# A change to a kernel

A Trainium2 kernel in raw Bass. Each change is traced through the code before it is run; then its result is given, and at the end why.

## The inputs

From the reference program:

~~~python
D_MODEL = 1024
BATCH = 1
SEQ = 256
DEPTH = 2
N_HEADS = 16
HEAD_DIM = D_MODEL // N_HEADS
N_MIXERS = 2
GRID_W = 64
NA_ROWS = 8
NA_COLS = 16
DIL_GROUPS = ((128, 1), (512, 4), (2048, 16))
N_GROUPS = len(DIL_GROUPS)
BAND_BLOCK = 128
D_FF = -(-8 * D_MODEL // (3 * 256)) * 256
RMS_EPS = 1e-6
NEG_INF = -1e30
N_A_LAYERS = (DEPTH + 1) // 2
N_B_LAYERS = DEPTH // 2
MEM_LEN = 256
EPS = 1e-6
N_NORMS = 8
D_FF_2 = 2816
RW_HEADS = 8
RW_HEAD_DIM = 64
RW_WIDTH = RW_HEADS * RW_HEAD_DIM
RW_DECAY_RANK = 64
RW_AAA_RANK = 64
RW_GATE_RANK = 128
RW_LN_EPS = 64e-5
RW_SIZES = (RW_WIDTH, RW_WIDTH, RW_WIDTH, RW_DECAY_RANK, RW_AAA_RANK, RW_GATE_RANK)
RW_IN = 3 * RW_WIDTH + RW_DECAY_RANK + RW_AAA_RANK + RW_GATE_RANK
RT_HEADS = 4
RT_KEY_DIM = 128
RT_VAL_DIM = 128
RT_WIDTH = RT_HEADS * RT_VAL_DIM
RT_CHUNK = 128
RT_ROPE_BASE = 10000.0
RT_SIZES = (RT_HEADS * RT_KEY_DIM, RT_HEADS * RT_KEY_DIM, RT_WIDTH, RT_WIDTH)
RT_IN = 2 * RT_HEADS * RT_KEY_DIM + 2 * RT_WIDTH
def setup_inputs(seed=0):
    out = dict(first_inputs(seed))
    for name, value in second_inputs(seed + 1).items():
        if name != "x":
            out[name + "_2"] = value
    return out
def setup_inputs(seed=0):
    import zlib
    import numpy as np
    out = dict(_drawn_inputs(seed))
    spreads = {}
    factors = {'mem_norm_g_2': 3.376,
     'rw_w2_2': 3.726,
     'rw_a0_2': 3.626,
     'rw_k_k_2': 2.827,
     'rw_ln_g_2': 6.831,
     'rw_ln_b_2': 6.542,
     'rt_gn_g_2': 6.495,
     'rt_gn_b_2': 6.355,
     'dsa_q_norm_g_2': 6.546,
     'dsa_kv_norm_g_2': 8.0,
     'sc_conv_b_2': 55.553}
    for name, (base, spread) in spreads.items():
        noise = np.random.default_rng([zlib.crc32(name.encode()), seed]).standard_normal(out[name].shape)
        drawn = base * np.exp(spread * noise) if base else spread * noise
        out[name] = __import__('jax').numpy.asarray(drawn.astype(out[name].dtype))
    for name, factor in factors.items():
        out[name] = (out[name] * factor).astype(out[name].dtype)
    return out
~~~

## The kernel

This version passes the check below. Parts that the changes do not touch are left out, as marked.

~~~python
from contextlib import ExitStack
import numpy as np
import concourse.bass as bass
from concourse import mybir
P = 128
D = 1024
T = 256
KT = D // P
FF = 2816
FT = FF // P
CHUNK = 2048
HEADS, HD = 16, 64
EPS = 1e-6
# ... lines 14 to 19 left out
STAGES = (
# ... lines 21 to 29 left out
NV = 0
# ... lines 31 to 49 left out
def small_parts(w):
    two = lambda a: a.reshape(2, P, 512).transpose(1, 0, 2).reshape(P, 1024)
    return {"wa2": np.concatenate([w["rw_w2_2"][0], w["rw_a2_2"][0]], axis=0), "g2": w["rw_g2_2"][0],
            "uq": two(w["dsa_w_uq_2"][0].reshape(256, 512)), "qi": two(w["dsa_w_qi_2"][0].reshape(256, 512)),
            "uk": w["dsa_w_uk_2"][0].reshape(4, P, P).transpose(1, 0, 2).reshape(P, 512),
            "uv": w["dsa_w_uv_2"][0].transpose(1, 0, 2).reshape(P, 512)}
def proj_chunks(kind):
    return {"na": 12, "ffn": FT, "dil": 36, "rwrt": 15, "xa": 6, "dsa": 9}[kind]
def out_tiles(kind):
# ... lines 59 to 65 stand in the diff
            return ctx.enter_context(nc.sbuf_tensor(name, shape, dt))
        sems = {}
# ... lines 68 to 71 left out
        NORM = {"sq": KT, "hi": KT, "lo": KT, "st": 1, "mv": 1, "rs": 1, "bc": 1, "rb": 1}
# ... lines 73 to 76 left out
        def shares(tag, group, adds):
            for n, by in adds.items():
                base[tag, n] = (f"{group}_{n}", count.get((group, n), 0))
                count[group, n] = base[tag, n][1] + by
        for s_, (kind_, _) in enumerate(stages):
# ... lines 82 to 88 stand in the diff
            return sem(base[tag, n][0] if (tag, n) in base else f"{tag}_{n}")
        def at(tag, n, value):
            return sg(tag, n), value + (base[tag, n][1] if (tag, n) in base else 0)
        xT = sb("xT", [P, KT, T])
        xh = sb("xh", [P, KT, T], F32R)
# ... lines 94 to 96 left out
        wlo = sb("wlo", [P, 3, CHUNK], F32R)
        vecs = sb("vecs", [P, NV])
        cst = sb("cst", [P, 3 * 128 + 16])
        rB = sb("rB", [P, T])
        rP = sb("rP", [P, T])
# ... lines 102 to 107 stand in the diff
        ar_at = -(-nc.sbuf_base // 64) * 64
        AR = nc.alloc_sbuf_tensor_at("AR", [P, 2 * FT, T], F32R, offset=ar_at)
        FS = (nc.sbuf_usable_end - ar_at - 16 * T * 4) // 4 // 16 * 16
        F0 = nc.alloc_sbuf_tensor_at("F0", [P, FS], F32, offset=ar_at + 16 * T * 4)
# ... lines 112 to 115 left out
        acc = [ctx.enter_context(nc.psum_tensor(f"acc{i}", [P, 512], F32)) for i in range(4)]
        pj = [ctx.enter_context(nc.psum_tensor(f"pj{i}", [P, 512], F32)) for i in range(3)]
        mb = ctx.enter_context(nc.psum_tensor("mb", [P, 512], F32))
        def v(name, k):
            return vecs[:, VCOL[name] + k:VCOL[name] + k + 1]
# ... lines 121 to 123 left out
        def arena():
            at = [0]
            def take(*shape):
                n = int(np.prod(shape))
                a = F0[:, at[0]:at[0] + n]
                at[0] += n
                assert at[0] <= FS, (at[0], FS)
                if len(shape) == 2:
                    a = a.rearrange("p (a b) -> p a b", b=shape[1])
                elif len(shape) == 3:
                    a = a.rearrange("p (a b c) -> p a b c", b=shape[1], c=shape[2])
                elif len(shape) == 4:
                    a = a.rearrange("p (a b c d) -> p a b c d", b=shape[1], c=shape[2], d=shape[3])
                return a
# ... lines 138 to 142 left out
        pj_free = sem("pj_free")
# ... lines 144 to 149 left out
        def chunk_loop(eng, w, n, body, peel=0, is_proj=False, last=False):
            g0, p0 = w.g, w.p
            for c in range(peel):
                body(c, g0 + c, (g0 + c) % 3, (g0 + c) // 3, p0 + c, (p0 + c) % 3)
            rest = n - peel
            q = max(0, (rest - 3) // 3) if last else rest // 3
            c0 = peel
            if q > 1:
                with eng.Fori(0, q) as i:
                    for j in range(3):
                        s = c0 + j
                        body(i * 3 + s, i * 3 + (g0 + s), (g0 + s) % 3, i + (g0 + s) // 3,
                             i * 3 + (p0 + s), (p0 + s) % 3)
                c0 += 3 * q
            for c in range(c0, n):
                body(c, g0 + c, (g0 + c) % 3, (g0 + c) // 3, p0 + c, (p0 + c) % 3)
            w.g += n
            if is_proj:
                w.p += n
        def mm3(o, slot, b, k_hi, k_lo, first, last, inc=None):
# ... lines 170 to 179 left out
        mid_tile = []
        split_tag = []
        def tile_fm(bank, half, slot, hs=xh, ls=xl, off=0, lofs=0):
# ... lines 183 to 185 left out
                    nc.tensor.wait_ge(*at(first_of, "lo", k + 1))
# ... lines 187 to 191 left out
        def pair_tm(bank, slot, hs=xh, ls=xl, off=0, lofs=0):
# ... lines 193 to 220 left out
        def act_hi(act, g, gs, it, c):
            if isinstance(g, int) and g + 3 >= NCH:
                return
            act.wait_ge(w_used, g + 1)
            act.wait_ge(w_raw[gs], (it + 2) * 16)
            nc.scalar.activation(whi[:, gs, :], raw[:, gs, :], ACT.Copy).then_inc(w_hi, 1)
        def dve_lo(dve, g, gs):
            if isinstance(g, int) and g + 3 >= NCH:
                return
# ... lines 230 to 237 stand in the diff
        SQ = F0[:, SQoff:SQoff + KT * T].rearrange("p (k t) -> p k t", t=T)
        def perm_view(a):
# ... lines 240 to 242 left out
        def stat_pe(pe, tag, k, src):
            pe.wait_ge(*at(tag, "sq", k + 1))
# ... lines 245 to 247 left out
            if k == KT - 1:
                x.then_inc(sg(tag, "st"), 1)
        def stats_pe(pe, tag, src=None):
            for k in range(KT):
                stat_pe(pe, tag, k, SQ if src is None else src)
        def stats_dve(dve, tag, half=1.0):
            dve.wait_ge(*at(tag, "st", 1))
            nc.vector.tensor_scalar(nt[:, 0:2], mb[:, 510:512], 1.0 / (D * half * half), EPS / (half * half),
                                    ALU.mult, ALU.add).then_inc(sg(tag, "mv"), 1)
        def stats_pool(gp, tag, rs):
            gp.wait_ge(*at(tag, "mv", 1))
            nc.gpsimd.tensor_tensor(rs, nt[:, 0:2], power[:, 0:2], ALU.pow).then_inc(sg(tag, "rs"), 1)
        def bcast_pe(pe, tag, rs):
            pe.wait_ge(*at(tag, "rs", 1))
            for t in range(2):
                last = nc.tensor.matmul(mb[:, t * P:(t + 1) * P], rs[:, t:t + 1].to_broadcast([P, P]), ident,
                                        start=True, stop=True)
            last.then_inc(sg(tag, "bc"), 1)
        def bcast_dve(dve, tag, dst):
            dve.wait_ge(*at(tag, "bc", 1))
            nc.vector.tensor_copy(dst, mb[:, 0:T]).then_inc(sg(tag, "rb"), 1)
            dve.wait_ge(*at(tag, "rb", 1))
        def pre_act(act, tag, gain, perm):
            for k in range(KT):
                if tag != "s0pre":
                    act.wait_ge(*at(tag, "x", k + 1))
                src = xT[:, k, :]
                nc.scalar.activation(SQ[:, k, :] if not perm else perm_view(SQ[:, k, :]),
                                     src if not perm else natural(src), ACT.Square).then_inc(sg(tag, "sq"), 1)
                nc.scalar.activation(xh[:, k, :] if not perm else perm_view(xh[:, k, :]),
                                     src if not perm else natural(src), ACT.Copy,
                                     scale=v(gain, k)).then_inc(sg(tag, "hi"), 1)
        def pre_lo(dve, tag, gain, perm, k):
# ... lines 281 to 283 left out
            nc.vector.scalar_tensor_tensor(f(xl[:, k, :]), n(xT[:, k, :]), v(gain, k), f(xh[:, k, :].bitcast(F32)),
                                           ALU.mult, ALU.subtract).then_inc(sg(tag, "lo"), 1)
# ... lines 286 to 299 left out
        def post_act(act, w, tag):
            for b in range(4):
# ... lines 302 to 305 left out
                nc.scalar.activation(SQ[:, 2 * b:2 * b + 2, :].rearrange("p k t -> p (k t)"), acc[b][:, :],
                                     ACT.Square).then_inc(sg(tag, "sq"), 2)
            act_phase(act, w, 1)
        def post_dve(dve, w, tag, gain, half, nxt):
            stats_dve(dve, tag, half)
            bcast_dve(dve, tag, rB[:, :])
            for k in range(KT):
# ... lines 313 to 315 left out
                nc.vector.tensor_tensor(xT[:, k, :], xT[:, k, :], tmp, ALU.add).then_inc(sg(nxt[0], "x"), 1)
                if nxt[1] and k > 0:
                    pre_lo(dve, nxt[0], nxt[1], nxt[2], k - 1)
            if nxt[1]:
# ... lines 320 to 326 stand in the diff
                pe.wait_ge(w_lo, g + 1)
                pe.wait_ge(*at(tag, ready, nk))
                for n in range(8):
                    for kk in range(2):
                        x = mm3(acc[n // 2][:, (n % 2) * T:(n % 2 + 1) * T], gs, kk * 8 + n, AR[:, k0 + kk, :],
                                AR[:, lo_at + k0 + kk, :], False, kk == 1)
                    if n == 7:
                        x.then_inc(w_used, 1)
                    elif n % 2:
                        x.then_inc(sg(post, "ob"), 1)
                    if n % 2 and n > 1:
                        stat_pe(pe, post, n - 3, SQ)
                        stat_pe(pe, post, n - 2, SQ)
                stat_pe(pe, post, 6, SQ)
                stat_pe(pe, post, 7, SQ)
                bcast_pe(pe, post, rsc[:, 0:2])
            def body(c, g, gs, it, p, ps):
                if isinstance(c, int) and c == nk // 2 - 1:
                    last_chunk(g)
                    return
                pe.wait_ge(w_lo, g + 1)
                for kk in range(2):
                    pe.wait_ge(*at(tag, ready, c * 2 + kk + 1))
                    for n in range(8):
                        if isinstance(c, int):
                            kt = 2 * c + kk
                            ah, al = AR[:, kt, :], AR[:, lo_at + kt, :]
                            first = kt == 0 and n % 2 == 0
                        else:
                            ah = AR[:, bass.ds(c * 2 + kk, 1), :]
                            al = AR[:, bass.ds(c * 2 + (kk + lo_at), 1), :]
# ... lines 358 to 367 stand in the diff
                pe.wait_ge(pj_free, p + 1)
                j = c % 3 if isinstance(c, int) else None
                tiles(c, (gs - w.g) % 3, pj[ps], gs).then_inc(w_used, 1)
                if after_chunk:
                    after_chunk.pop(0)()
            chunk_loop(pe, w, n, body, peel=min(n, len(after_chunk)), is_proj=True)
        def pair_pe(pe, w):
            tag = split_tag.pop()
            for c in range(2):
                pe.wait_ge(w_lo, w.g + c + 1)
                pe.wait_ge(pj_free, w.p + c + 1)
            for k in range(KT):
                pe.wait_ge(*at(tag, "lo", k + 1))
# ... lines 381 to 390 left out
        def attn_pe(pe, tag, units, u0, deep=2, after=lambda i: None):
            def scores(u, U):
                if u >= 2:
                    pe.wait_ge(*at(tag, "sm", u - 1))
                if "ready" in U:
                    pe.wait_ge(pj_free, 3 + U["ready"])
# ... lines 397 to 399 left out
                last.then_inc(sg(tag, "s"), 1)
# ... lines 401 to 426 left out
        def attn_dve(dve, tag, units, u0, finish, after=lambda i: None, busy=()):
# ... lines 428 to 454 left out
        def attn_act(act, tag, units, u0, finish, after=lambda i: None):
            def exps(u, U):
                act.wait_ge(*at(tag, "sm", u + 1))
                S = Sb[:, u % 2, 0:U["nk"]]
                nc.scalar.activation(S, S, ACT.Exp, bias=sm[:, u % 2:u % 2 + 1],
                                     accum_out=sm[:, 2 + u % 2:3 + u % 2]).then_inc(sg(tag, "p"), 1)
# ... lines 461 to 482 left out
        def split_out(tag, perm, o_bank=o_bank):
            def dst(a):
                return a if not perm else a.rearrange("p (l r) -> p r l", r=4)
            def src(a):
                return a if not perm else a.rearrange("p (r l) -> p r l", r=4)
            def hi(grp):
                nc.scalar.activation(dst(AR[:, grp, :]), src(o_bank(grp)), ACT.Copy).then_inc(sg(tag, "oh"), 1)
            def lo(dve):
# ... lines 491 to 497 left out
        def ffn(tag):
# ... lines 499 to 502 left out
            M = F0[:, sh + 1024:sh + 1280]
            def pe_f(pe, w):
# ... lines 505 to 511 left out
            def dve_f(dve, w):
                def body(c, g, gs, it, p, ps):
                    dve.wait_ge(w_used, g + 1)
                    nc.vector.tensor_tensor(GU.rearrange("p (a t) -> p a t", a=2),
                                            pj[ps][:, :].rearrange("p (a t) -> p a t", a=2),
                                            rP[:, None, :].to_broadcast([P, 2, T]), ALU.mult).then_inc(pj_free, 1)
                    if not isinstance(c, int) or c:
                        dve_lo(dve, g, gs)
                    dve.wait_ge(*at(tag, "th", c + 1))
                    nc.vector.scalar_tensor_tensor(A, TH, 1.0, GU[:, 0:T], ALU.add, ALU.mult)\
                        .then_inc(sg(tag, "a"), 1)
                    dve.wait_ge(*at(tag, "a", c + 1))
                    nc.vector.scalar_tensor_tensor(M, A, 0.5, GU[:, T:2 * T], ALU.mult, ALU.mult)\
                        .then_inc(sg(tag, "m"), 1)
                    dve.wait_ge(*at(tag, "hi2", c + 1))
                    nc.vector.tensor_tensor(AR[:, bass.ds(c + FT, 1), :] if not isinstance(c, int) else AR[:, c + FT, :],
                                            M, (AR[:, bass.ds(c, 1), :] if not isinstance(c, int)
                                                else AR[:, c, :]).bitcast(F32),
                                            ALU.subtract).then_inc(sg(tag, "lo2"), 1)
                chunk_loop(dve, w, FT, body, peel=2, is_proj=True)
                out_dve(dve, w, FT)
            def act_f(act, w):
                def body(c, g, gs, it, p, ps):
                    if not isinstance(c, int) or c != 1:
                        act_hi(act, g, gs, it, c)
                    if isinstance(c, int) and c == 0:
                        act_hi(act, g + 1, (g + 1) % 3, (g + 1) // 3, c)
                    act.wait_ge(pj_free, p + 4)
                    nc.scalar.activation(TH, GU[:, 0:T], ACT.Tanh, scale=0.5).then_inc(sg(tag, "th"), 1)
                    act.wait_ge(*at(tag, "m", c + 1))
                    nc.scalar.activation(AR[:, bass.ds(c, 1), :] if not isinstance(c, int) else AR[:, c, :],
                                         M, ACT.Copy).then_inc(sg(tag, "hi2"), 1)
# ... lines 544 to 549 stand in the diff
            ntr = 2 if na else 6
            QBs, KBs, VBs = ([take(ntr, T) for _ in range(2)], [take(ntr, T) for _ in range(2)],
                             [take(ntr, 2, P) for _ in range(2)])
# ... lines 553 to 568 left out
            def units_of(ps_):
                QB, KB, VB = QBs[ps_ % 2], KBs[ps_ % 2], VBs[ps_ % 2]
                out_ = []
                for hl in range(2):
                    for hp_ in range(2):
                        for t in range(2):
# ... lines 575 to 578 left out
                            if na:
                                sc = [(QB[rows, hl, tt], KB[rows, hl, :], 0, T)]
                                pv = [(VB[:, hl, j, rows], j * P) for j in range(2)]
                                nk = T
# ... lines 583 to 585 left out
                            else:
# ... lines 587 to 592 left out
                                nk = 512
# ... lines 594 to 599 left out
            def pe_f(pe, w):
# ... lines 601 to 613 left out
            def dve_f(dve, w):
                def evac(ps_, c):
# ... lines 616 to 619 left out
                    def fm(half, d, scale):
                        return nc.vector.scalar_tensor_tensor(d, bank[:, half * T:(half + 1) * T], scale, rP[:, :],
                                                              ALU.mult, ALU.mult)
# ... lines 623 to 641 left out
                nc.vector.tensor_copy(nt[:, 8:9], rsc[:, 2:3]).then_inc(sg(tag, "tab"), 1)
# ... lines 643 to 651 left out
            def act_f(act, w):
# ... lines 653 to 656 left out
            def load(sp):
                if na:
                    for i in range(4):
                        rows = slice(64 * (i % 2), 64 * (i % 2) + 64)
                        for r in range(4):
                            src = bass.AP(tensor=rpb.tensor, offset=(7 - i + r) * 31 + 15,
                                          ap=[[HEADS * 465, 64], [465, HEADS], [1, 64]])
                            sp.dma_start(NB[rows, i // 2, :, r * 64:(r + 1) * 64], src).then_inc(sg(tag, "tl"), 16)
                    sp.dma_start(MK, c_dram("na_mask")).then_inc(sg(tag, "tl"), 16)
                else:
                    sp.dma_start(DM.rearrange("p a n -> p (a n)"), c_dram("dist")).then_inc(sg(tag, "tl"), 16)
            return pe_f, dve_f, act_f, load
        def xattn(tag, kind):
# ... lines 670 to 683 stand in the diff
                          soft=lambda S, ps: nc.vector.tensor_scalar(S, ps, P ** -0.5, None, ALU.mult),
                          out=o_bank(h)[:, t * P:(t + 1) * P], grp=h, end=t == 1)
                     for h in range(XH) for t in range(2)]
            def pe_f(pe, w):
                def k_tiles(c, j, bank, slot):
                    tile_fm(bank, 0, slot, AR, AR, 16, 24)
                    return tile_fm(bank, 1, slot, AR, AR, 16, 24)
# ... lines 691 to 700 stand in the diff
                pe.wait_ge(pj_free, 3 + w.p)
                attn_pe(pe, tag, units, 0)
                out_pe(pe, w, 4, 8, tag, "od")
            def dve_f(dve, w):
                def fm(dst, scaled):
                    def body(c, g, gs, it, p, ps):
                        dve.wait_ge(w_used, g + 1)
                        src = pj[ps][:, :].rearrange("p (a t) -> p a t", a=2)
                        d = dst[:, 2 * c:2 * c + 2, :]
# ... lines 710 to 754 stand in the diff
            CQ = take(3, T)
            C2 = take(3, T)
            CK = take(T)
            WI = take(2, 8)
# ... lines 759 to 768 left out
            SC = take(2, T)
            MBs = take(2, T)
            CA = take(2, T)
            M8 = take(2, 8)
# ... lines 773 to 779 stand in the diff
            for h in range(DH):
                for t in range(2):
                    units.append(dict(
# ... lines 783 to 789 left out
            def pe_f(pe, w):
# ... lines 791 to 801 left out
                pe.wait_ge(S("sq"), 3)
# ... lines 803 to 810 left out
                pe.wait_ge(S("rs"), 1)
# ... lines 812 to 848 left out
                for h in range(DH):
                    rows = slice(64 * (h % 2), 64 * (h % 2) + 64)
                    last = nc.tensor.matmul(acc[h // 4][rows, (h // 2 % 2) * T:(h // 2 % 2 + 1) * T],
# ... lines 852 to 858 stand in the diff
                    bank = pj[w.p % 3]
                    for half in range(2):
                        i = 2 * c + half
                        src = bank[:, half * T:(half + 1) * T]
# ... lines 863 to 868 left out
                    x.then_inc(pj_free, 1)
# ... lines 870 to 875 left out
                nc.vector.tensor_scalar(nt[:, 2:4], mb[:, 510:512], 1.0 / 128, EPS, ALU.mult, ALU.add)\
                    .then_inc(S("mv"), 1)
                dve.wait_ge(S("bc"), 1)
# ... lines 879 to 906 left out
                dve.wait_ge(S("ld"), 32)
# ... lines 908 to 914 left out
                nc.vector.scalar_tensor_tensor(MBs, MBs, -1e30, CA, ALU.add, ALU.add).then_inc(S("mask"), 1)
                dve.wait_ge(S("mask"), 1)
                attn_dve(dve, tag, units, 0, lambda grp: None)
                for k in range(8):
                    kt = (k + 4) % 8
                    dve.wait_ge(S("oh"), k + 1 if k < 4 else 8)
# ... lines 921 to 927 stand in the diff
                    if c == 1:
                        act.wait_ge(pj_free, 3 + w.p)
                        for k in range(3):
                            nc.scalar.activation(C2[:, k, :], CQ[:, k, :], ACT.Square).then_inc(S("sq"), 1)
                act.wait_ge(S("q"), 3)
                for d, bank in ((QT[:, 0:2], acc[1]), (QT[:, 2:4], acc[2]), (QI[:, 0:2], acc[3]), (QI[:, 2:4], pj[0])):
                    nc.scalar.activation(d.rearrange("p a t -> p (a t)"), bank[:, :], ACT.Copy).then_inc(S("qc"), 1)
                nc.scalar.activation(CT.rearrange("p a t -> p (a t)"), mb[:, 0:T], ACT.Copy).then_inc(S("qc"), 1)
                act.wait_ge(S("ql"), 1)
                for b in range(4):
                    nc.scalar.activation(QL[:, 2 * b:2 * b + 2, :].rearrange("p a t -> p (a t)"), acc[b][:, :],
                                         ACT.Copy).then_inc(S("qlc"), 1)
# ... lines 940 to 946 left out
                def fin(grp):
                    nc.scalar.activation(OL[:, grp, :], o_bank(grp), ACT.Copy).then_inc(sg(tag, "od"), 1)
                attn_act(act, tag, units, 0, fin)
                act.wait_ge(S("cv"), 4)
                for k in range(4):
                    nc.scalar.activation(AR[:, 4 + k, :], hb[:, k, :], ACT.Copy).then_inc(S("oh"), 1)
                act.wait_ge(S("o"), 1)
# ... lines 954 to 960 stand in the diff
                act.dma_start(CA.rearrange("p a t -> p (a t)"), c_dram("causal")).then_inc(S("ld"), 16)
            return pe_f, dve_f, act_f, load
        def group_norm(dve, Y, n, sq, st, eps):
# ... lines 964 to 967 left out
            link(dve, nc.vector.tensor_tensor(sq, Y, Y, ALU.mult))
            link(dve, nc.vector.tensor_reduce(st[:, m:2 * m], sq, AXX, ALU.add))
            link(dve, nc.vector.tensor_scalar(st[:, m:2 * m], st[:, m:2 * m], 1.0 / n, eps, ALU.mult, ALU.add))
            rsqrt(dve, st[:, 0:m], st[:, m:2 * m], m, st[:, 2 * m:3 * m], st[:, 3 * m:4 * m])
# ... lines 972 to 978 stand in the diff
                if len(shape) == 2:
                    a = a.rearrange("p (a b) -> p a b", b=shape[1])
# ... lines 981 to 989 left out
            V = f(4096, 4, T)
# ... lines 991 to 1008 left out
            ST = Sb[:, :, :].rearrange("p a (b h n) -> p (a b) h n", b=2, n=C)
# ... lines 1010 to 1022 left out
            HW0, HA0 = nt[:, 8:12], nt[:, 12:16]
            SWP = f(10560, P)
            rt_stat = f(10700, 64)
            M2 = f(5120, T)
# ... lines 1027 to 1032 stand in the diff
                return slice(64 * (h % 2), 64 * (h % 2) + 64)
            def u4(bank):
                return bank[:, :].rearrange("p (a n) -> p a n", n=P)
            def pe_f(pe, w):
# ... lines 1037 to 1045 left out
                pe.wait_ge(pj_free, 3 + w.p)
                pe.wait_ge(Sx("ld"), 16 * 7)
# ... lines 1048 to 1051 left out
                rb = [pj[0], pj[1], pj[2], mb]
                for h in range(4):
# ... lines 1054 to 1057 left out
                    last.then_inc(Sx("rs"), 1)
# ... lines 1059 to 1193 left out
                for i in range(4):
                    for t in range(2):
                        last = nc.tensor.transpose(acc[2 + i // 2][:, (i % 2) * T + t * P:(i % 2) * T + (t + 1) * P],
# ... lines 1197 to 1203 stand in the diff
                dve.wait_ge(Sx("pad"), 1)
                rw_dst = [R[:, i] for i in range(4)] + [K_[:, i] for i in range(4)] + [V[:, i] for i in range(4)] \
                    + [XWG[:, 0], XWG[:, 1]]
                for c in range(15):
                    dve.wait_ge(w_used, w.g + 1)
                    bank = pj[w.p % 3]
                    for half in range(2):
                        src = bank[:, half * T:(half + 1) * T]
# ... lines 1212 to 1228 left out
                    x.then_inc(pj_free, 1)
# ... lines 1230 to 1233 left out
                dve.wait_ge(pj_free, 3 + w.p)
                dve.wait_ge(Sx("ld"), 16 * 7)
# ... lines 1236 to 1243 left out
                rb = [pj[0], pj[1], pj[2], mb]
# ... lines 1245 to 1361 left out
                for c in range(4):
# ... lines 1363 to 1374 left out
                    if c < 3:
                        dve.wait_ge(Sx("sp"), c + 1)
                        src = acc[3][:, 0:4 * C].rearrange("p (a n) -> p a n", n=C)
                        if c:
                            link(dve, nc.vector.tensor_tensor(ST[:, c, :, :], src, ST[:, c - 1, :, :], ALU.add))
                            src = ST[:, c, :, :]
# ... lines 1381 to 1397 left out
                for i in range(4):
                    Y = YF[:, i, :]
                    link(dve, nc.vector.tensor_scalar(Y, acc[2 + i // 2][:, (i % 2) * T:(i % 2 + 1) * T], v("ln_g", i),
                                                      v("ln_b", i), ALU.mult, ALU.add))
                    link(dve, nc.vector.tensor_tensor(Y, Y, V[:, i, :], ALU.add))
                    nc.vector.tensor_tensor(Y, Y, G[:, i, :], ALU.mult).then_inc(Sx("yf"), 1)
                for i in range(4):
# ... lines 1405 to 1411 stand in the diff
                act.wait_ge(pj_free, 3 + w.p)
                fl = lambda a: a.rearrange("p a t -> p (a t)")
                nc.scalar.activation(fl(TG), fl(RG), ACT.Tanh, scale=0.5).then_inc(Sx("tg"), 1)
                nc.scalar.activation(XWG[:, 1, :], XWG[:, 1, :], ACT.Tanh, scale=0.5).then_inc(Sx("sxg"), 1)
# ... lines 1416 to 1423 left out
                nc.scalar.activation(KS, KK, ACT.Square).then_inc(Sx("kks"), 1)
                act.wait_ge(Sx("h0"), 1)
                act.wait_ge(Sx("lr"), 1)
                for dst, banks, off in ((LD, (pj[0], pj[1]), HW0), (A, (acc[0], acc[1]), HA0)):
                    for i in range(4):
                        x = nc.scalar.activation(dst[:, i, :], banks[i // 2][:, (i % 2) * T:(i % 2 + 1) * T], ACT.Tanh,
                                                 scale=0.5, bias=off[:, i:i + 1])
# ... lines 1431 to 1434 left out
                for t in range(2):
                    act.wait_ge(Sx("vt"), t + 1)
                    nc.scalar.activation(TM[:, 2, t, :], acc[t][:, :], ACT.Copy).then_inc(Sx("vtc"), 1)
                act.wait_ge(Sx("L"), 1)
                nc.scalar.activation(fl(E1), fl(L), ACT.Exp).then_inc(Sx("e"), 1)
                nc.scalar.activation(fl(E2), fl(L), ACT.Exp, scale=-1.0).then_inc(Sx("e"), 1)
# ... lines 1441 to 1447 left out
                for lv in range(6):
                    for g in range(4):
                        act.wait_ge(Sx("Qp"), 4 * lv + g + 1)
                        nc.scalar.activation(AM[:, 4 * g:4 * g + 4, 3, :], u4(zb[g]), ACT.Copy).then_inc(Sx("Q"), 1)
# ... lines 1452 to 1458 stand in the diff
                    act.dma_start(dst, src).then_inc(Sx("ld"), 16)
                act.dma_start(WA2, small[:, SCOL["wa2"][0]:SCOL["wa2"][0] + 512]).then_inc(Sx("ld"), 16)
                act.dma_start(G2, small[:, SCOL["g2"][0]:SCOL["g2"][0] + 512]).then_inc(Sx("ld"), 16)
            return pe_f, dve_f, act_f, load
        from_stage = {"ffn": lambda tag, k: ffn(tag), "na": mixer, "dil": mixer, "xa": xattn, "dsa": dsa, "rwrt": rwrt}
        plan = []
        for s, (kind, idx) in enumerate(stages):
# ... lines 1466 to 1471 left out
        def _(sp):
            for k in range(KT):
                sp.dma_start(xT[:, k, :], xin[:, k, :]).then_inc(loaded, 16)
            sp.dma_start(vecs[:, :], vecs_d).then_inc(loaded, 16)
            sp.dma_start(cst[:, 0:384], consts_d[:, 0:384]).then_inc(loaded, 16)
            sp.dma_start(cst[:, 384:400], c_dram("slopes")).then_inc(loaded, 16)
            for j in range(3):
                sp.dma_start(raw[:, j, :], wstream[j, :, :]).then_inc(w_raw[j], 16)
# ... lines 1480 to 1484 left out
            for g in range(NCH // 3 * 3, NCH):
                sp.wait_ge(w_lo, g - 2)
                sp.dma_start(raw[:, g % 3, :], wstream[g, :, :]).then_inc(w_raw[g % 3], 16)
# ... lines 1488 to 1511 left out
        def _(dve):
            w = Walk()
            nc.vector.memset(nt[:, :], 0.0).then_inc(pj_free, 3)
            dve.wait_ge(pj_free, 3)
            dve.wait_ge(loaded, 16 * (KT + 3))
            pre_dve(dve, "s0pre", f"{plan[0][1]}{plan[0][2]}_pre", plan[0][1] == "dil")
            for j in range(3):
                dve.wait_ge(w_hi, j + 1)
                nc.vector.tensor_tensor(wlo[:, j, :], raw[:, j, :], whi[:, j, :].bitcast(F32),
                                        ALU.subtract).then_inc(w_lo, 1)
# ... lines 1522 to 1533 left out
        @block.gpsimd
        def _(gp):
            nc.gpsimd.memset(power[:, :], -0.5).then_inc(sem("power"), 1)
# ... lines 1537 to 1548 stand in the diff
        @block.tensor
        def _(pe):
            w = Walk()
# ... lines 1552 to 1557 left out
def extra_tiles(kind, idx, w):
    if kind == "xa":
        fm = [fm_tile(w[n][idx], h * P) for n in ("xa_wq_2", "xa_wk_2") for h in range(4)]
# ... lines 1561 to 1605 left out
def host_arrays(stages, w):
    chunks = []
    for kind, idx in stages:
# ... lines 1609 to 1613 left out
    stream = np.stack(chunks)
    cols = lambda a: np.ascontiguousarray(np.asarray(a).reshape(-1, P).T)
    gains = {}
    for kind, idx in STAGES:
        if kind == "ffn" and idx < 2:
            a = (w["norm_ffn_pre"][idx], w["norm_ffn_post"][idx])
        elif kind in ("na", "dil"):
# ... lines 1621 to 1627 left out
    gains.update(mem_g=w["mem_norm_g_2"], mu=w["rw_mu_2"][0], w0=w["rw_w0_2"][0], a0=w["rw_a0_2"][0],
                 k_k=w["rw_k_k_2"][0], k_a=w["rw_k_a_2"][0], r_k=w["rw_r_k_2"][0], ln_g=w["rw_ln_g_2"][0],
                 ln_b=w["rw_ln_b_2"][0], gn_g=w["rt_gn_g_2"][0], gn_b=w["rt_gn_b_2"][0],
                 qn=w["dsa_q_norm_g_2"][0], kvn=w["dsa_kv_norm_g_2"][0], cw0=w["sc_conv_w_2"][0, 0],
                 cw1=w["sc_conv_w_2"][0, 1], cw2=w["sc_conv_w_2"][0, 2], cb=w["sc_conv_b_2"][0])
# ... lines 1633 to 1639 stand in the diff
    return np.stack([p_[63 - q:63 - q + len(a)] for q in range(64)])
def const_tables():
# ... lines 1642 to 1682 left out
        at, n = SCOL[name]
        s[:, at:at + n] = a
    return s
def kernel(**inputs):
# ... lines 1687 to 1689 left out
    arrays = host_arrays(STAGES, w)
    nc = bacc.Bacc("TRN2", target_bir_lowering=False, num_devices=1)
# ... lines 1692 to 1698 stand in the diff
    return np.ascontiguousarray(y.transpose(1, 0, 2).reshape(D, T).T)[None]
~~~

## The check

Each version is built for the chip and then run in the instruction-level simulator with its race detector on. The run must end, and the outputs must be finite and agree with the reference within bounds. A version can fail by a data race, a semaphore race, a deadlock, NaN or inf, wrong values, a read of memory that it has not written, or a refusal by the build. The simulator fills memory that was never written with NaN and refuses most reads of bytes that still belong to an earlier tile.

## Change 1, to the kernel above

~~~diff
--- before.py
+++ after.py
@@ -59,7 +59,7 @@
     return {"na": 8, "ffn": FT, "dil": 8, "rwrt": 8, "xa": 4, "dsa": 8}[kind]
 def n_chunks(stages):
     return sum(proj_chunks(k) + out_tiles(k) // 2 for k, _ in stages)
-def build_program(nc, stages, wstream, xin, memin, vecs_d, consts_d, rpb, small, out):
+def build_program(nc, stages, wstream, xin, memin, memtok, vecs_d, consts_d, rpb, small, out):
     NCH = n_chunks(stages)
     with ExitStack() as ctx:
         def sb(name, shape, dt=F32):
@@ -82,7 +82,7 @@
             shares(f"s{s_}pre", "pre", {**NORM, "x": KT if s_ else 0})
             shares(f"s{s_}", "ffn" if kind_ == "ffn" else "attn", ADDS[kind_])
             if kind_ == "xa":
-                shares(f"s{s_}m", "mem", {**NORM, "n": KT, "ld": 16})
+                shares(f"s{s_}m", "mem", {"ld": 32, "sq": 2, "mv": 1, "rs": 1, "bc": 1, "rb": 1, "hi": KT, "lo": KT})
             shares(f"s{s_}post", "post", {"sq": KT, "st": 1, "mv": 1, "rs": 1, "bc": 1, "rb": 1, "ob": 3})
         shares("end", "pre", {"x": KT})
         def sg(tag, n):
@@ -102,6 +102,8 @@
         rsc = sb("rsc", [P, 4])
         nt = sb("nt", [P, 16])
         power = sb("power", [P, 4])
+        mn = sb("mn", [P, 8])
+        rM = sb("rM", [P, T])
         sm = sb("sm", [P, 16])
         Sb = sb("Sb", [P, 2, 512])
         PTb = sb("PTb", [P, 2, 512])
@@ -230,8 +232,11 @@
             dve.wait_ge(w_hi, g + 4)
             nc.vector.tensor_tensor(wlo[:, gs, :], raw[:, gs, :], whi[:, gs, :].bitcast(F32),
                                     ALU.subtract).then_inc(w_lo, 1)
-        def out_dve(dve, w, nk):
-            chunk_loop(dve, w, nk // 2 - 1, lambda c, g, gs, it, p, ps: dve_lo(dve, g, gs), peel=1, last=True)
+        def out_dve(dve, w, nk, beside=lambda dve, c: None):
+            def body(c, g, gs, it, p, ps):
+                dve_lo(dve, g, gs)
+                beside(dve, c)
+            chunk_loop(dve, w, nk // 2 - 1, body, peel=1, last=True)
         def act_phase(act, w, n, is_proj=False):
             chunk_loop(act, w, n, lambda c, g, gs, it, p, ps: act_hi(act, g, gs, it, c), is_proj=is_proj)
         SQoff = FS - KT * T
@@ -320,7 +325,7 @@
                 pre_lo(dve, nxt[0], nxt[1], nxt[2], KT - 1)
             dve_lo(dve, w.g, w.g % 3)
             w.g += 1
-        def out_pe(pe, w, nk, lo_at, tag, ready):
+        def out_pe(pe, w, nk, lo_at, tag, ready, beside=lambda pe, c: None):
             post = tag + "post"
             def last_chunk(g):
                 gs, k0 = g % 3, nk - 2
@@ -358,10 +363,14 @@
                             first = False
                         x = mm3(acc[n // 2][:, (n % 2) * T:(n % 2 + 1) * T], gs, kk * 8 + n, ah, al, first, False)
                 x.then_inc(w_used, 1)
+                beside(pe, c)
             n = nk // 2
             chunk_loop(pe, w, n, body, peel=1, last=True)
-        def out_act(act, w, nk):
-            chunk_loop(act, w, nk // 2 - 1, lambda c, g, gs, it, p, ps: act_hi(act, g, gs, it, c), peel=1, last=True)
+        def out_act(act, w, nk, beside=lambda act, c: None):
+            def body(c, g, gs, it, p, ps):
+                act_hi(act, g, gs, it, c)
+                beside(act, c)
+            chunk_loop(act, w, nk // 2 - 1, body, peel=1, last=True)
         def proj_pe(pe, w, n, tiles):
             def body(c, g, gs, it, p, ps):
                 pe.wait_ge(w_lo, g + 1)
@@ -544,6 +553,42 @@
                 chunk_loop(act, w, FT, body, peel=2, is_proj=True)
                 out_act(act, w, FT)
             return pe_f, dve_f, act_f
+        mem_hi, mem_lo = AR[:, 16:24, :], AR[:, 24:32, :]
+        mem_raw = F0[:, 16 * T:24 * T].rearrange("p (k t) -> p k t", t=T)
+        mem_tok = F0[:, 24 * T:32 * T].rearrange("p (t n) -> p t n", n=D)
+        mem_junk = F0[:, 32 * T:40 * T].rearrange("p (t n) -> p t n", n=D)
+        mem_rs = mn[:, 0:2]
+        def mem_pe(pe, mt, c):
+            if c == 2:
+                bcast_pe(pe, mt, mem_rs)
+        def mem_act(act, mt, c):
+            if c == 0:
+                act.wait_ge(*at(mt, "ld", 32))
+                for t in range(2):
+                    nc.scalar.activation(mem_junk[:, t, :], mem_tok[:, t, :], ACT.Square,
+                                         accum_out=mn[:, 2 + t:3 + t]).then_inc(sg(mt, "sq"), 1)
+            if c == 1:
+                for k in range(KT):
+                    nc.scalar.activation(mem_hi[:, k, :], mem_raw[:, k, :], ACT.Copy, scale=v("mem_g", k))\
+                        .then_inc(sg(mt, "hi"), 1)
+        def mem_dve(dve, mt, c):
+            if c == 1:
+                dve.wait_ge(*at(mt, "sq", 2))
+                nc.vector.tensor_scalar(mn[:, 4:6], mn[:, 2:4], 1.0 / D, EPS, ALU.mult, ALU.add)\
+                    .then_inc(sg(mt, "mv"), 1)
+            if c == 2:
+                for k in range(KT):
+                    dve.wait_ge(*at(mt, "hi", k + 1))
+                    nc.vector.scalar_tensor_tensor(mem_lo[:, k, :], mem_raw[:, k, :], v("mem_g", k),
+                                                   mem_hi[:, k, :].bitcast(F32), ALU.mult, ALU.subtract)\
+                        .then_inc(sg(mt, "lo"), 1)
+                bcast_dve(dve, mt, rM[:, :])
+        def mem_load(act, mt):
+            act.dma_start(mem_tok, memtok).then_inc(sg(mt, "ld"), 16)
+            act.dma_start(mem_raw, memin).then_inc(sg(mt, "ld"), 16)
+        def mem_pool(gp, mt):
+            gp.wait_ge(*at(mt, "mv", 1))
+            nc.gpsimd.tensor_tensor(mem_rs, mn[:, 4:6], power[:, 0:2], ALU.pow).then_inc(sg(mt, "rs"), 1)
         def mixer(tag, kind):
             take = arena()
             na = kind == "na"
@@ -670,14 +715,11 @@
             XH = 4
             take = arena()
             take(16, T)
-            MR = take(KT, T)
-            MS = take(KT, T)
+            take(16, T)
             Q = take(XH, T)
             Kb = take(XH, T)
             V = take(2, XH * P)
-            rM = take(T)
             hi_f, lo_f = split_out(tag, False)
-            rs = nt[:, 12:14]
             mt = tag + "m"
             units = [dict(scores=[(Q[:, h, t * P:(t + 1) * P], Kb[:, h, :], 0, T)],
                           pv=[(V[:, j, h * P:(h + 1) * P], j * P) for j in range(2)], nk=T,
@@ -691,10 +733,6 @@
                 def v_tiles(c, j, bank, slot):
                     return pair_tm(bank, slot, AR, AR, off=16, lofs=24)
                 pair_pe(pe, w)
-                mid_tile.pop()()
-                pe.wait_ge(*at(tag + "pre", "rb", 1))
-                stats_pe(pe, mt, MS)
-                bcast_pe(pe, mt, rs)
                 pe.wait_ge(*at(mt, "lo", KT))
                 proj_pe(pe, w, 2, k_tiles)
                 proj_pe(pe, w, 2, v_tiles)
@@ -710,45 +748,28 @@
                         if scaled:
                             x = nc.vector.tensor_tensor(d, src, rP[:, None, :].to_broadcast([P, 2, T]), ALU.mult)
                         else:
-                            x = nc.vector.tensor_copy(d, src)
+                            x = nc.vector.tensor_tensor(d, src, rM[:, None, :].to_broadcast([P, 2, T]), ALU.mult)
                         x.then_inc(pj_free, 1)
                         if c or not scaled:
                             dve_lo(dve, g, gs)
                     chunk_loop(dve, w, 2, body, is_proj=True)
                 fm(Q, True)
-                stats_dve(dve, mt)
-                bcast_dve(dve, mt, rM)
-                for k in range(KT):
-                    nc.vector.scalar_tensor_tensor(MR[:, k, :], MR[:, k, :], v("mem_g", k), rM, ALU.mult, ALU.mult)\
-                        .then_inc(sg(mt, "n"), 1)
-                for k in range(KT):
-                    dve.wait_ge(*at(mt, "hi", k + 1))
-                    nc.vector.tensor_tensor(AR[:, 24 + k, :], MR[:, k, :], AR[:, 16 + k, :].bitcast(F32),
-                                            ALU.subtract).then_inc(sg(mt, "lo"), 1)
                 fm(Kb, False)
                 def vbody(c, g, gs, it, p, ps):
                     dve.wait_ge(w_used, g + 1)
-                    nc.vector.tensor_copy(V[:, :, 2 * c * P:(2 * c + 2) * P],
-                                          pj[ps][:, :].rearrange("p (t n) -> p t n", t=2))\
-                        .then_inc(pj_free, 1)
+                    for t in range(2):
+                        x = nc.vector.tensor_scalar(V[:, t, 2 * c * P:(2 * c + 2) * P], pj[ps][:, t * T:(t + 1) * T],
+                                                    mem_rs[:, t:t + 1], None, ALU.mult)
+                    x.then_inc(pj_free, 1)
                     dve_lo(dve, g, gs)
                 chunk_loop(dve, w, 2, vbody, is_proj=True)
                 attn_dve(dve, tag, units, 0, lo_f(dve))
                 out_dve(dve, w, 4)
             def act_f(act, w):
-                act.wait_ge(*at(mt, "ld", 16))
-                for k in range(KT):
-                    nc.scalar.activation(MS[:, k, :], MR[:, k, :], ACT.Square).then_inc(sg(mt, "sq"), 1)
-                act_phase(act, w, 2, is_proj=True)
-                for k in range(KT):
-                    act.wait_ge(*at(mt, "n", k + 1))
-                    nc.scalar.activation(AR[:, 16 + k, :], MR[:, k, :], ACT.Copy).then_inc(sg(mt, "hi"), 1)
-                act_phase(act, w, 4, is_proj=True)
+                act_phase(act, w, 6, is_proj=True)
                 attn_act(act, tag, units, 0, hi_f)
                 out_act(act, w, 4)
-            def load(act):
-                act.dma_start(MR, memin).then_inc(sg(mt, "ld"), 16)
-            return pe_f, dve_f, act_f, load
+            return pe_f, dve_f, act_f
         def dsa(tag, kind):
             DH, TOPK = 8, 64
             take = arena()
@@ -773,7 +794,7 @@
             hb, bb, cb_ = HB[:, 0:4, :], HB[:, 4:8, :], HB[:, 8:12, :]
             dst_tiles = [CQ[:, 0], CQ[:, 1], CQ[:, 2], CK, None] + [HB[:, i] for i in range(12)] + [None]
             S = lambda n: sem(f"{tag}_{n}")
-            M = Sb[:, 0, 0:T]
+            nmt = f"s{int(tag[1:]) + 1}m"
             def ql(h):
                 return 4 * (h % 2) + h // 2
             units = []
@@ -852,7 +873,7 @@
                                             UV[:, h * 64:(h + 1) * 64], OL[:, h, :], start=True, stop=True)
                 last.then_inc(S("o"), 1)
                 pe.wait_ge(S("rdy"), 8)
-                out_pe(pe, w, 8, 8, tag, "rdy")
+                out_pe(pe, w, 8, 8, tag, "rdy", lambda pe, c: mem_pe(pe, nmt, c))
             def dve_f(dve, w):
                 for c in range(9):
                     dve.wait_ge(w_used, w.g + 1)
@@ -921,7 +942,7 @@
                     src = hb[:, kt - 4, :] if kt >= 4 else acc[kt // 2][:, (kt % 2) * T:(kt % 2 + 1) * T]
                     nc.vector.tensor_tensor(AR[:, 8 + kt, :], src, AR[:, kt, :].bitcast(F32), ALU.subtract)\
                         .then_inc(S("rdy"), 1)
-                out_dve(dve, w, 8)
+                out_dve(dve, w, 8, lambda dve, c: mem_dve(dve, nmt, c))
             def act_f(act, w):
                 for c in range(9):
                     act_phase(act, w, 1, is_proj=True)
@@ -954,7 +975,9 @@
                 for k in range(4):
                     nc.scalar.activation(AR[:, k, :], acc[k // 2][:, (k % 2) * T:(k % 2 + 1) * T], ACT.Copy)\
                         .then_inc(S("oh"), 1)
-                out_act(act, w, 8)
+                act.wait_ge(S("rdy"), 8)
+                mem_load(act, nmt)
+                out_act(act, w, 8, lambda act, c: mem_act(act, nmt, c))
             def load(act):
                 a, n = SCOL["uq"]
                 act.dma_start(SM, small[:, a:a + 3072]).then_inc(S("ld"), 16)
@@ -972,7 +995,7 @@
             return nc.vector.tensor_tensor(Y, Y, st[:, 0:m].unsqueeze(2).to_broadcast([P, m, n]), ALU.mult)
         def rwrt(tag, kind):
             RH, C = 8, 64
-            assert FS >= 21000
+            assert FS >= 20800
             def f(at, *shape):
                 n = int(np.prod(shape))
                 a = F0[:, at:at + n]
@@ -1027,6 +1050,7 @@
             YF = f(0, 4, T)
             rw_stat = AM[:, 8, 3, :]
             Sx = lambda n: sem(f"{tag}_{n}")
+            nmt = f"s{int(tag[1:]) + 1}m"
             RKs = P ** -0.5
             LAM = float(np.exp(-0.5))
             def hrows(h):
@@ -1197,7 +1221,7 @@
                                                    YP[:, t, i * P:(i + 1) * P], ident)
                 last.then_inc(Sx("yt"), 1)
                 pe.wait_ge(Sx("rdy"), 8)
-                out_pe(pe, w, 8, 8, tag, "rdy")
+                out_pe(pe, w, 8, 8, tag, "rdy", lambda pe, c: mem_pe(pe, nmt, c))
             def dve_f(dve, w):
                 nc.vector.memset(Sb[:, 0, 0:1], 0.0)
                 nc.vector.memset(Sb[:, 1, 0:1], 0.0).then_inc(Sx("pad"), 1)
@@ -1405,7 +1429,7 @@
                     dve.wait_ge(Sx("rhi"), 5 + i)
                     nc.vector.tensor_tensor(AR[:, 8 + i, :], YF[:, i, :], AR[:, i, :].bitcast(F32), ALU.subtract)\
                         .then_inc(Sx("rdy"), 1)
-                out_dve(dve, w, 8)
+                out_dve(dve, w, 8, lambda dve, c: mem_dve(dve, nmt, c))
             def act_f(act, w):
                 for c in range(15):
                     act_phase(act, w, 1, is_proj=True)
@@ -1452,7 +1476,9 @@
                 for i in range(4):
                     act.wait_ge(Sx("yf"), i + 1)
                     nc.scalar.activation(AR[:, i, :], YF[:, i, :], ACT.Copy).then_inc(Sx("rhi"), 1)
-                out_act(act, w, 8)
+                act.wait_ge(Sx("rdy"), 8)
+                mem_load(act, nmt)
+                out_act(act, w, 8, lambda act, c: mem_act(act, nmt, c))
             def load(act):
                 for dst, src in ((DEC.rearrange("p a n -> p (a n)"), c_dram("decay")), (ROC, c_dram("rot_c")),
                                  (ROS, c_dram("rot_s")), (SCANM, c_dram("scan")), (SWP, c_dram("swap"))):
@@ -1537,12 +1563,12 @@
             gp.wait_ge(sem("power"), 1)
             stats_pool(gp, "s0pre", rsc[:, 2:4])
             for s, kind, idx, fns in plan:
-                if kind == "xa":
-                    stats_pool(gp, f"s{s}m", nt[:, 12:14])
                 if kind == "dsa":
                     gp.wait_ge(sem(f"s{s}_mv"), 1)
                     nc.gpsimd.tensor_tensor(nt[:, 8:12], nt[:, 0:4], power[:, 0:4], ALU.pow)\
                         .then_inc(sem(f"s{s}_rs"), 1)
+                if kind in ("dsa", "rwrt"):
+                    mem_pool(gp, f"s{s + 1}m")
                 stats_pool(gp, f"s{s}post", rsc[:, 0:2])
                 if s + 1 < len(plan):
                     stats_pool(gp, f"s{s + 1}pre", rsc[:, 2:4])
@@ -1633,7 +1659,8 @@
     vec = np.concatenate([cols(gains[n]) for n, _ in VECS], axis=1)
     fm = lambda a: np.ascontiguousarray(a.T.reshape(KT, P, T).transpose(1, 0, 2))
     small = small_weights(w)
-    return dict(wstream=stream, xin=fm(w["x"][0]), memin=fm(w["mem_2"][0]), vecs=vec, consts=const_tables(),
+    return dict(wstream=stream, xin=fm(w["x"][0]), memin=fm(w["mem_2"][0]),
+                memtok=w["mem_2"][0].reshape(2, P, D).transpose(1, 0, 2), vecs=vec, consts=const_tables(),
                 rpb=shifted_rows(w["na_rpb"][0].reshape(-1)), small=small)
 def shifted_rows(a):
     p_ = np.concatenate([np.zeros(63, np.float32), a])
@@ -1692,7 +1719,7 @@
     aps = {n: nc.dram_tensor("in_" + n, a.shape, mybir.dt.from_np(a.dtype), kind="ExternalInput").ap()
            for n, a in arrays.items()}
     out = nc.dram_tensor("out", (P, KT, T), F32, kind="ExternalOutput").ap()
-    build_program(nc, STAGES, aps["wstream"], aps["xin"], aps["memin"], aps["vecs"], aps["consts"], aps["rpb"],
+    build_program(nc, STAGES, aps["wstream"], aps["xin"], aps["memin"], aps["memtok"], aps["vecs"], aps["consts"], aps["rpb"],
                   aps["small"], out)
     r = run_bass_kernel_spmd(nc, [{"in_" + n: a for n, a in arrays.items()}], core_ids=[0])
     y = r.results[0]["out"]
~~~

### Trace

1. Hunks in order.
- `build_program` gains `memtok`; the "mem" group becomes ld 32, sq 2, mv, rs, bc, rb 1, hi and lo 8.
- New SBUF: `mn` [P,8] and `rM` [P,256]; `F0` shrinks.
- `out_dve`, `out_pe` and `out_act` gain `beside`.
- New `mem_*` helpers touch AR 16..31, F0 16T..40T, `mn`, `rM` and PSUM `mb`.
- `xattn` drops MR, MS, its own stats and its load; K is scaled by `rM`, V by `mem_rs`.
- `dsa` and `rwrt` call the helpers with `nmt` = s+1; the rwrt assert becomes 20800.
- Pool order changes; host arrays and `kernel` pass `memtok`.

2. Loop trips. `out_pe` with nk=8 has n=4, peel=1, rest=3, q=max(0,0)=0, so c=0,1,2,3 are all static. At c=3 the body takes `last_chunk(g)` and returns before `beside`. `out_dve` and `out_act` have n=3, rest=2, q=0, so c=0,1,2. Every `c ==` test meets an int and each helper fires once.

3. Semaphore totals. ld: two DMAs of 16 against a wait for 32. sq: two increments against 2. mv, rs, bc, rb one each; hi and lo eight each. All match the group entry, provided an xa stage follows at s+1. The STAGES lines are left out.

4. Could the helpers deadlock? ACT at c=0 waits ld 32, then gives sq. DVE at c=1 has `dve_lo` waiting `w_hi` g0+5, which ACT gives after `w_used` g0+2, that is after PE chunk 1. DVE then gives mv, Pool gives rs, and PE at c=2 passes `bcast_pe`. PE gives `w_used` for chunk 2 before `beside`, so ACT and DVE at c=2 move on. Pool runs `mem_pool` after dsa's own rs and before the post stats, in the order the values arrive. No cycle.

5. Memory under the new loads. F0 begins at AR tile 16, so `mem_hi` is F0 0..8T, `mem_lo` 8T..16T, `mem_raw` 16T..24T, token rows 24T..32T, junk 32T..40T = 10240. `SQ` starts at FS-2048, at least 18752, clear of all. ACT issues the loads after `act.wait_ge(S("rdy"), 8)`. DVE's rdy comes after its last read of HB or YF; PE's last UV and OL reads are covered by `S("o")`, which ACT waited for. In rwrt the yt transposes precede the DVE work. The output projection reads AR 0..15 only. No overlap is visible.

6. Values. `memtok` gives partition p, slot t the token t*128+p; the Square with `accum_out` sums its 1024 features; mv divides by D and adds EPS; Pool takes the power -0.5. K is feature-major, so scaling by a row of `rM` per token column is right. V has tokens on partitions, so `mem_rs[:, t:t+1]` is right, with pj columns t*256..(t+1)*256. The gain is applied in hi and lo, and the token scale factors out of the matmul. DVE's read of `mem_rs` follows rs through PE's bc. Operands are legal: Pool touches SBUF only, and the scalars are [P,1].

7. Removed waits in xattn. `mid_tile.pop()()` goes, along with the wait on the pre stage's rb. Whoever now runs that closure lies in the left-out lines of `tile_fm` or `pair_pe`; `tile_fm` is called next by `k_tiles`. This stays unsettled. The removed rb wait stood before `stats_pe(pe, mt, MS)`, whose output is read at columns 510:512 of `mb`, while rb marks a read of `mb[:, 0:T]`: disjoint columns, same bank.

8. Does the new use of `mb` keep such an order? PE at c=2 writes `mb[:, 0:256]` and gives bc. DVE at c=2 runs `dve_lo`, then eight `scalar_tensor_tensor`, then `bcast_dve`, which waits bc and copies `mb[:, 0:T]` into `rM`, giving rb. The next PE writes to `mb` are the `stat_pe(pe, post, ...)` calls in `last_chunk`.

9. What stands between that copy and those writes? `last_chunk` waits `w_lo` g+1 with g = g0+3, so g0+4. Each `dve_lo(g)` makes chunk g+3, so this value comes from DVE's c=0 trip, two trips before the copy. It also waits "rdy" 8, older still. Then `stat_pe` waits post "sq", given by ACT's Square, which reads acc after PE's own "ob". ACT at c=2 waits `w_used` and `w_raw`; nothing printed there waits on DVE's `mem_lo` work or on mt's rb. Lines 302 to 305 of `post_act` are left out, but that helper never receives mt.

10. By hand at c=2: after `w_used`, ACT converts 2048 columns, DVE subtracts 2048 columns, then does eight 256-column ops, then the copy. PE meanwhile does 8 `mm3` up to n=3 and, once "sq" 1 and 2 arrive, starts the statistics. The stats at n=3, 5, 7 and the two final ones span the time at which the copy may run. No semaphore forbids either order.

11. Is the disjointness of columns enough? The Trainium skill's PSUM page says a TensorE write and a VectorE read of one bank and quadrant at once collide even at disjoint columns, and tells authors to guard by bank and quadrant, not by address. Both accesses cover 128 partitions of the single bank `mb`. So disjoint columns do not close it. The data itself would survive a `first_mm` clear, so the values are not the fault.

12. The post `bcast_pe`, which rewrites `mb[:, 0:256]`, waits post rs; that comes from mv, which DVE issues after waiting mt's rb. That pair is ordered. Only the `stat_pe` writes are exposed.

13. Space: 264 floats per partition are added and the assert is relaxed by 200. The total cannot be formed from printed lines.

14. Weighing: values, counts and SBUF reuse close. The moved broadcast leaves DVE's read of `mb` unordered with PE's post statistics in the same bank. Forecast: a PSUM bank conflict reported as a data race. The remaining doubt is whether the check sees disjoint columns as a conflict, together with the unseen `mid_tile` lines.

Verdict before the run: it fails with a data race (chance of passing: 37 in 100).

### Result

The version failed with a data race.

~~~text
PsumBankConflict: PSUM bank conflict (core 0): PE WRITE(mb) and the earlier DVE READ(mb) both use PSUM bank 7, partitions 0-31, and nothing orders them: the earlier instruction is DVE instruction #1296 and engine PE is only synchronized with DVE instructions through #1286.
Prior Instruction I-4811 : DVE TensorCopy wait:S[mem_bc]>=1 out=[dt.float32@rM_set:[[256, 128], [1, 256]]] in=[dt.float32@mb_set:[[512, 128], [1, 256]]]  update:S[mem_rb]++1
Current Instruction I-14525 :  PE Matmult wait:S[post_sq]>=41 out=[dt.float32@mb_set+510:[[512, 128], [1, 1]]] in=[dt.float32@cst_set+128:[[400, 128], [1, 1]], dt.float32@F0_50_set+18928:[[20976, 128], [1, 128]]] start_tensor_calc=True stop_tensor_calc=False tile_size=(128, 128) tile_position=(0, 0) 
~~~

## Trying a fix

Steps 8 to 11 of the trace found this. The DVE `TensorCopy` that gives `mem_rb`, #1296, reads `mb`; PE is ordered only through #1286 when its statistics matmul writes column 510 of bank 7. A repair can make PE wait for mt's "rb"; inside `mem_pe` that serves both callers.

~~~diff
--- before.py
+++ after.py
@@ -562,4 +562,5 @@
             if c == 2:
                 bcast_pe(pe, mt, mem_rs)
+                pe.wait_ge(*at(mt, "rb", 1))
         def mem_act(act, mt, c):
             if c == 0:
~~~

The copy itself increments "rb", so every `stat_pe` of `last_chunk` comes after the read. No cycle is visible: the copy needs "bc", "hi" and the third `dve_lo`, and PE gives "bc" and chunk 2's `w_used` before it waits. The count stays one and no space is added. What remains is the removed `mid_tile.pop()()`, whose closure likely runs in `tile_fm`; were it lost, a deadlock in `xattn` would show next. Chance of passing: 71 in 100.

The patched version passed the check.

The pass confirms that ordering PE behind mt's "rb" removes the conflict, and shows no deadlock from the removed `mid_tile.pop()()`; `tile_fm` as the closure's place was a guess at left-out lines and stays unproven. The patched version was not run on a chip. The fault is cured with more order than needed: `last_chunk`'s first eight `mm3` calls lose their overlap with the copy. A wait before its first `stat_pe`, at n=3, would also do.

## Why change 1 failed

The deciding rule is the Trainium skill's PSUM page: guard by bank and quadrant, not by address. It measured TensorE writes against VectorE reads colliding on trn2 even at disjoint columns, with error 1004 and mostly wrong read data. On a chip the collision comes when the two accesses overlap in time, and here nothing forbids that.

The old `xattn` was protected: DVE copied `rM` first, then gave "n" and "lo", and PE waited `*at(mt, "lo", KT)`. The move puts "lo" before the copy, and it puts the statistics of `last_chunk` before PE's wait for "lo".

The trace in hindsight. The forecast was right. Steps 8 to 11 decided it, and they hold: they name the copy into `rM`, the `stat_pe` writes, the missing order and the bank rule. Step 9 leaves out the link by "rs", which likely explains how PE knows DVE through #1286.

Steps 3, 7 and 13 rested on left-out lines. The runs settle what mattered in them: the patched version passes with the same stage order, the removed `mid_tile` call and the new buffers; the message shows `F0` rows of 20976, above the asserted 20800. Step 14's doubt over disjoint columns is settled too: the checker objects at column 510 against 0 to 255. No second fault was named.

To carry over. When work on a shared PSUM bank, such as a broadcast and the copy out of it, moves beside another stage's work, find what orders each of its accesses with every access by another engine to the same bank and quadrant. Disjoint columns do not replace that order.
